# A change to a kernel

A Trainium2 kernel in raw Bass. Each change is traced through the code before it is run; then its result is given, and at the end why.

## The inputs

From the reference program:

~~~python
D_MODEL = 1024
BATCH = 1
SEQ = 1024
DEPTH = 2
DEC_BATCH = 8
DEC_SEQ = 4
PAST_LEN = 8192
PAGE_SIZE = 128
MIX_WIDTH = D_MODEL
MLA_DIM = MIX_WIDTH // 2
RWKV_DIM = MIX_WIDTH // 4
CONV_DIM = MIX_WIDTH - MLA_DIM - RWKV_DIM
MLA_HEADS = 8
MLA_V_DIM = MLA_DIM // MLA_HEADS
MLA_NOPE_DIM = 64
MLA_ROPE_DIM = 32
MLA_Q_RANK = 192
MLA_KV_RANK = 128
ROPE_THETA = 10000.0
ATTN_SCALE = (MLA_NOPE_DIM + MLA_ROPE_DIM) ** -0.5
Q_BLOCK = 128
RWKV_HEAD_DIM = 64
RWKV_HEADS = RWKV_DIM // RWKV_HEAD_DIM
DECAY_LORA = 64
ICLR_LORA = 64
GATE_LORA = 128
GN_EPS = 64e-5
CONV_WIDTH = 3
MLA_PROJ = MLA_Q_RANK + MLA_KV_RANK + MLA_ROPE_DIM
RWKV_PROJ = 3 * RWKV_DIM + DECAY_LORA + ICLR_LORA + GATE_LORA
CONV_PROJ = 3 * CONV_DIM
IN_COLS = MLA_PROJ + RWKV_PROJ + CONV_PROJ
N_GROUPS = 4
EXPERTS_PER_GROUP = 8
N_EXPERTS = N_GROUPS * EXPERTS_PER_GROUP
TOP_K = 2
EXPERT_FF = 256
MOE_BLOCK = 128
ALPHA = (2 * DEPTH) ** 0.25
BETA = (8 * DEPTH) ** -0.25
LN_EPS = 1e-5
RMS_EPS = 1e-6
~~~

The reference program's inputs, by name, type and shape:

~~~text
x_prompt: float32 [1, 1024, 1024]
x_sample: float32 [8, 4, 1024]
cache_ckv: float32 [2, 640, 128, 128]
cache_krope: float32 [2, 640, 128, 32]
state_wkv: float32 [2, 8, 4, 64, 64]
state_shift: float32 [2, 8, 1024]
state_conv: float32 [2, 8, 2, 256]
page_table: int32 [8, 64]
ln_in_g: float32 [1024]
ln_in_b: float32 [1024]
w_in: float32 [2, 1024, 2144]
g_qn: float32 [2, 192]
w_uq: float32 [2, 192, 8, 96]
g_kvn: float32 [2, 128]
w_uk: float32 [2, 128, 8, 64]
w_uv: float32 [2, 128, 8, 64]
mu_shift: float32 [2, 1024]
w0: float32 [2, 256]
w_decay: float32 [2, 64, 256]
a0: float32 [2, 256]
w_iclr: float32 [2, 64, 256]
w_gate_out: float32 [2, 128, 256]
k_k: float32 [2, 256]
k_a: float32 [2, 256]
r_k: float32 [2, 4, 64]
lnx_g: float32 [2, 256]
lnx_b: float32 [2, 256]
conv_w: float32 [2, 3, 256]
w_out: float32 [2, 1024, 1024]
ln1_g: float32 [2, 1024]
ln1_b: float32 [2, 1024]
w_group_router: float32 [2, 1024, 4]
b_group_router: float32 [2, 4]
w_expert_router: float32 [2, 1024, 32]
b_expert_router: float32 [2, 32]
w_exp_gate: float32 [2, 32, 1024, 256]
w_exp_up: float32 [2, 32, 1024, 256]
w_exp_down: float32 [2, 32, 256, 1024]
ln2_g: float32 [2, 1024]
ln2_b: float32 [2, 1024]
~~~

## The kernel

This version passes the check below. Parts that the changes do not touch are left out, as marked.

~~~python
from contextlib import ExitStack
import math
import numpy as np
import concourse.bass as bass
from concourse import mybir
F32 = mybir.dt.float32
I32 = mybir.dt.int32
ACT = mybir.ActivationFunctionType
ALU = mybir.AluOpType
AX = mybir.AxisListType
ds = bass.ds
L, D, P = 2, 1024, 128
SEQ, NB, NT = 1024, 8, 4
NPT = SEQ // P
TILES = NPT + 1
# ... lines 16 to 20 left out
MLA = QR + KR + RR
# ... lines 22 to 27 left out
NE, FF, BLK = 32, 256, 64
# ... lines 29 to 32 left out
SKIP = L * NE * P
# ... lines 34 to 53 left out
C_REV = C_ROWM + NB
C_VALID = C_REV + NE
C_PMOD = C_VALID + TILES
C_MH = C_PMOD + 1
C_OWN, C_TO_A = C_MH + 1, C_MH + 1 + NE
# ... lines 59 to 61 left out
C_QUAD = C_SEG4 + WS
C_END = C_QUAD + 1
NCB = -(-TOK // BLK)
Q_COL, Q_BLK, Q_FIRST = 0, P, P + NCB - 1
Q_TOK = Q_FIRST + NE
Q_END = Q_TOK + 2 * TILES
# ... lines 68 to 78 left out
R_END = 868
# ... lines 80 to 131 left out
        self.sem, self.count, self.made = sem, {}, 0
    def plan(self, stage, steps):
        for s in steps:
            assert (stage, s) not in self.count, (stage, s)
            self.count[stage, s] = len(self.count) + 1
    def at(self, stage, step):
        return self.count[stage, step]
    def mark(self, stage, step):
        self.made += 1
        assert self.count[stage, step] == self.made, (stage, step, self.count[stage, step], self.made)
        return 1
# ... lines 143 to 171 left out
def plan(T):
    heads, three = range(NH), range(3)
    T["dve"].plan("init", ["zero", "idx"])
    for l in range(L + 1):
# ... lines 176 to 198 left out
        for i, j in zip(order, order[1:]):
# ... lines 200 to 203 left out
            if i == NPT:
# ... lines 205 to 207 left out
                for n, side in (("pe_a", PE_S0), ("act_a", ACT_S0), ("dve_a", DVE_S0), ("pool_a", POOL_S0)):
                    for step in side:
                        T[n].plan(("a", l, i if step[0] == "1" else j), [step[1:]])
                continue
            if i:
                for n, own in (("pe_a", PE_A), ("act_a", ACT_A), ("dve_a", DVE_A)):
                    for step in own:
                        T[n].plan(("a", l, i - 1 if step[0] == "1" else i), [step[1:]])
            for n, seam in (("pe_a", PE_SEAM), ("act_a", ACT_SEAM), ("dve_a", DVE_SEAM), ("pool_a", POOL_SEAM)):
                for step in seam:
                    t = i if step[0] == "1" else j
                    if t is not None:
                        T[n].plan(("a", l, t), [step[1:]])
# ... lines 221 to 227 left out
        for i in range(NPT + 1):
            if i:
                two = i > 4
                pts = [[f"pt{h}.0"] + ([f"pt{h}.1"] if two else []) for h in heads]
                if i == NPT:
                    T["pe_b"].plan(("att", l, i - 1), ["s0"])
                    T["pe_b"].plan(("satt", l, i - 1), PE_SATT[-1:])
                T["pe_b"].plan(("att", l, i - 1), ["s0", "s1"][i == NPT:] + sum([pts[h] + ([f"s{h + 2}"] if h + 2 < NH else []) + ([f"pv{h // 2}"] if h % 2 else [])
# ... lines 236 to 238 left out
                else:
                    begun = ["p0", "pt0.0", "p1"] + pts[0][1:] + sum([[f"p{h + 1}"] + pts[h] for h in (1, 2)], [])
                T["act_b"].plan(("att", l, i - 1), begun + sum([([f"p{h + 1}"] if h + 1 < NH else []) + pts[h] for h in range(3, NH)], []) + ["R"])
                T["dve_b"].plan(("att", l, i - 1), [f"s{h}" for h in heads] + ["rden", "a"])
            if i < NPT:
# ... lines 244 to 249 stand in the diff
                T["pe"].plan(("lg", l, n - 1), ["xT"])
# ... lines 251 to 263 stand in the diff
        T["pe"].plan(("moe", l), ["gu0"])
        T["act"].plan(("moe", l), ["gu0"])
        T["dve"].plan(("moe", l), ["xT0", "xT1", "hid0", "xT2"])
        for p in range(NE):
            T["pe"].plan(("moe", l), ([f"dn{p - 1}"] if p else []) + [f"hT{p}"] + ([f"gu{p + 1}"] if p + 1 < NE else []))
            T["act"].plan(("moe", l), ([f"dn{p - 1}"] if p else []) + [f"hT{p}"] + ([f"gu{p + 1}"] if p + 1 < NE else []))
            T["dve"].plan(("moe", l), ([f"yb{p - 1}"] if p else []) + ([f"hid{p + 1}"] if p + 1 < NE else []) + ([f"xT{p + 3}"] if p + 3 < NE else []))
# ... lines 271 to 273 left out
def build(nc, a, o, scratch):
    with ExitStack() as ctx:
        def sem(name):
            return ctx.enter_context(nc.semaphore(name))
        T = {n: Track(sem(n + "_done")) for n in "pe act dve pool pe_a act_a dve_a pool_a pe_b act_b dve_b pe_s act_s dve_s".split()}
        plan(T)
        pe_m, act_m, dve_m, pool_m, pe_a, act_a, dve_a, pool_a, pe_b, act_b, dve_b, pe_s, act_s, dve_s = T.values()
# ... lines 281 to 294 left out
        def sb(name, shape, dt=F32, scope=ctx):
            return scope.enter_context(nc.sbuf_tensor(name, shape, dt))
        cst = sb("cst", [P, C_END])
        ident, ones = cst[:, C_ID:C_ID + P], cst[:, C_ONES:C_ONES + P]
        vec, vech, omu = sb("vec", [P, V_END]), sb("vech", [P, 6]), sb("omu", [P, 8])
        rows = sb("rows", [P, R_END])
        carry, xss, cvss, shp, cvs = sb("carry", [P, 16]), sb("xss", [P, 8, WS]), sb("cvss", [P, 6, WS]), sb("shp", [P, 8, WS]), sb("cvs", [P, 96])
        gates, m8, den, rden, negm = sb("gates", [P, 2, TILES]), sb("m8", [P, 8]), sb("den", [P, 8]), sb("rden", [P, 8]), sb("negm", [P, 8])
# ... lines 303 to 306 left out
        dga = sb("dga", [P, 2 * TILES], I32)
        idall = sb("idall", [P, 4 * NE], I32)
        rowA, offA = sb("rowA", [P, NE], I32), sb("offA", [1, NE], I32)
        erow = sb("erow", [P, 1])
        bns, lnt = sb("bns", [P, 2, 12]), sb("lnt", [P, 2, 4])
        with ExitStack() as s:
            c_a, c_b, c_x, c_h = ([sb(f"c_{n}{u}", [P, D], scope=s) for u in three] for n in "abxh")
# ... lines 314 to 316 left out
            stage, mst = [sb(f"stage{u}", [P, 512], scope=s) for u in range(5)], [sb(f"mst{u}", [P, MLA], scope=s) for u in range(2)]
# ... lines 318 to 340 left out
        with ExitStack() as s:
            w_out = sb("w_out", [P, 8, D], scope=s)
            o_mixT, o_h = ([sb(f"o_{n}{u}", [P, D], scope=s) for u in three] for n in ("mixT", "h"))
            o_x, o_xT, lnr1 = sb("o_x", [P, D], scope=s), sb("o_xT", [P, D], scope=s), sb("lnr1", [P, 2 * D], scope=s)
            wr, lg = sb("wr", [P, 8, 36], scope=s), sb("lg", [P, TILES, 36], scope=s)
            r_t = [sb(f"r_t{k}", [P, 288], scope=s) for k in range(12)]
            r_pos, r_cnt, r_n64 = sb("r_pos", [P, 14 * TILES], scope=s), sb("r_cnt", [P, NE, NCB], scope=s), sb("r_n64", [P, 2 * TILES, NCB - 1], scope=s)
            r_k, r_col = sb("r_k", [P, 2 * TILES, NE], scope=s), sb("r_col", [P, 2 * TILES, P], scope=s)
            r_own, rcst = sb("r_own", [P, 2 * TILES, NE], scope=s), sb("rcst", [P, Q_END], scope=s)
            r_e, r_sum = sb("r_e", [P, 2, TILES * NE], scope=s), sb("r_sum", [P, TILES, NE], scope=s)
            r_who = sb("r_who", [P, NE, NE], scope=s)
            r_part, r_g = sb("r_part", [P, 4 * P], scope=s), sb("r_g", [P, 36 + 5 * TILES], scope=s)
        with ExitStack() as s:
            xb = [sb(f"xb{k}", [P, D], scope=s) for k in range(2)]
# ... lines 355 to 360 left out
        X = [grams[:, 512 * k:512 * k + 512].rearrange("p (h t) -> p h t", h=4) for k in range(10)]
# ... lines 362 to 383 left out
        ps = ctx.enter_context(nc.psum_tensor("ps", [P, 4096], F32))
        pA, pB, pC, pD = (ps[:, 1024 * k:1024 * k + 1024] for k in range(4))
        bank = [ps[:, 512 * k:512 * k + 512] for k in range(8)]
        K, Q = bank[:4], bank[4:]
        K01, K23 = ps[:, 0:1024], ps[:, 1024:2048]
# ... lines 389 to 405 left out
        def _(sp):
# ... lines 407 to 417 left out
            def load_state(l):
                for dst, src in ((vec[:], "vec"), (shp[:].rearrange("p f t -> p (f t)"), "shp"), (cvs[:], "cvs")):
                    sp.dma_start(dst, a[src][l]).then_inc(state_in, 16)
                sp.dma_start(rows[:], a["rows"][l:l + 1].to_broadcast([P, R_END])).then_inc(state_in, 16)
            def load_norm(l):
                if l:
                    sp.wait_ge(act_m.sem, act_m.at(("moe", l - 1), f"dn{NE - 1}"))
# ... lines 425 to 427 left out
                sp.dma_start(lnr[:], a[gb[0]][gb[1]:gb[1] + 1].to_broadcast([P, 2 * D])).then_inc(lnr_in, 16)
# ... lines 429 to 436 left out
            def store_feature(l, g, f):
# ... lines 438 to 440 left out
                sp.dma_start(pd[f * P:f * P + P, LEAD + 512 * g:LEAD + 512 * g + 512], stage[n % 4][:]).then_inc(pd_out[n % 4], 16)
            def store_rows_in(l, t):
                W = P if t < NPT else WS
                sp.wait_ge(act_m.sem, act_m.at(("proj", l), f"M{t}"))
# ... lines 445 to 473 left out
            def store_cache(l, i):
                W = WS if i == NPT else P
                sp.wait_ge(dve_a.sem, dve_a.at(("a", l, i), "rows"))
# ... lines 477 to 498 left out
            def load_w_out(l, k):
                sp.dma_start(w_out[:, k, :], a["w_out"][l][:, D * k:D * k + D]).then_inc(w_out_s[OUT_PLACE[k]], 16)
# ... lines 501 to 512 left out
            def first_experts(l):
# ... lines 514 to 520 left out
                sp.wait_ge(pe_m.sem, pe_m.at(("out", l, TILES - 1), "q1"))
                load_gu(l, 3)
                load_dn(l, 3)
                sp.wait_ge(pe_m.sem, pe_m.at(("lg", l, TILES - 1), "lg"))
# ... lines 525 to 535 left out
            sp.dma_start(cst[:], a["cst"]).then_inc(consts_in, 16)
            sp.dma_start(flat(pidx), a["pidx"]).then_inc(consts_in, 16)
            for l in range(L):
# ... lines 539 to 547 left out
                if l == 0:
                    sp.wait_ge(dve_m.sem, dve_m.at("init", "zero"))
                    for q in range(2):
                        sp.dma_start(mixd[NPT][:, 512 * q:512 * q + 512], stage[4][:]).then_inc(zero_out, 16)
                    sp.dma_start(pd.rearrange("(f p) t -> p f t", p=P)[:, :, 0:LEAD], stage[4][:, 0:NF * LEAD].rearrange("p (f t) -> p f t", f=NF)).then_inc(zero_out, 16)
# ... lines 553 to 586 left out
                sp.dma_start(lnr1[:], a["ln1"][l:l + 1].to_broadcast([P, 2 * D])).then_inc(ln1_in, 16)
                sp.dma_start(flat(wr), a["wr"][l]).then_inc(ln1_in, 16)
                for n, i in enumerate(OUT_ORDER):
                    u = n % 3
                    if n >= 3:
                        sp.wait_ge(pe_m.sem, pe_m.at(("out", l, n - 3), "q1"))
# ... lines 593 to 607 left out
                sp.dma_start(rcst[:], a["rcst"]).then_inc(rcst_in, 16)
# ... lines 609 to 620 left out
        def _(pool):
# ... lines 622 to 624 left out
            def ln_root(stage):
                pool.wait_ge(dve_m.sem, dve_m.at(stage, "v"))
                rsqrt(lnt[:, stage[2] % 2, 2:3], [P, 1]).then_inc(pool_m.sem, pool_m.mark(stage, "rstd"))
# ... lines 628 to 668 left out
            def rows_in(l, p):
                if p >= 2:
                    pool.wait_ge(dve_m.sem, dve_m.at(("moe", l), f"xT{p - 2}"))
                for q in four:
                    pool.indirect_dma_start(xb[p % 2][:, 256 * q:256 * q + 256], None, x_quarters, bass.IndirectOffsetOnAxis(ap=idall[:, NE * q + p:NE * q + p + 1], axis=0),
                                            bounds_check=4 * TOK - 1, oob_is_err=False).then_inc(xb_in[p % 2], 16)
            def fetch(dst, src, row, p, in_):
                pool.indirect_dma_start(dst, None, src, bass.IndirectOffsetOnAxis(ap=row[:, p:p + 1], axis=0),
                                        bounds_check=SKIP - 1, oob_is_err=False).then_inc(in_, 16)
            w_gu, w_dn = (a[w].rearrange("e p n -> (e p) n") for w in ("w_gu", "w_dn"))
            def guA(l, p):
                if p >= A_SLOTS:
                    pool.wait_ge(pe_m.sem, pe_m.at(("moe", l), f"gu{p - A_SLOTS}"))
                fetch(wA[p % A_SLOTS][:, 0:4096], w_gu, rowA, p, guA_in[p % A_SLOTS])
            def dnA(l, p):
                if p >= A_SLOTS:
                    pool.wait_ge(pe_m.sem, pe_m.at(("moe", l), f"dn{p - A_SLOTS}"))
                fetch(wA[p % A_SLOTS][:, 4096:SLOT], w_dn, rowA, p, dnA_in[p % A_SLOTS])
            def gather(l, t):
                if t >= 3:
                    pool.wait_ge(dve_m.sem, dve_m.at(("norm", l, t - 3), "v"))
                for k, c in enumerate((c_a, c_b)):
                    pool.indirect_dma_start(c[t % 3][:], None, ybd[:], bass.IndirectOffsetOnAxis(ap=dga[:, TILES * k + t:TILES * k + t + 1], axis=0)).then_inc(ya_in[t % 3], 16)
            for t in range(TILES):
                ln_root(("norm", 0, t))
            for l in range(L):
# ... lines 695 to 700 left out
                for i in range(NPT):
                    later_pages(l, i)
                    if i + 1 < NPT:
                        row_root(l, i + 1)
                        first_pages(l, i + 1)
                        key_root(l, i + 1)
# ... lines 707 to 712 stand in the diff
                pool.wait_ge(dve_m.sem, dve_m.at(("route", l), "rows"))
                guA(l, 0)
                rows_in(l, 1)
                guA(l, 1)
                dnA(l, 0)
                for p in range(2, NE):
# ... lines 719 to 730 left out
        def _(pe):
            def tr(out, in_, w=P):
                s = w if isinstance(w, slice) else slice(0, w)
# ... lines 734 to 736 left out
            def transposed_rows(l, t):
                W = P if t < NPT else WS
                pe.wait_ge(dve_m.sem, dve_m.at(("norm", l, t), "x"))
                if t >= 2:
                    pe.wait_ge(act_m.sem, act_m.at(("proj", l), f"h{t - 2}"))
                elif l:
                    pe.wait_ge(act_m.sem, act_m.at(("moe", l - 1), f"dn{NE - 1}"))
# ... lines 744 to 747 left out
            def feature(l, g, f):
                n = g * NF + f
                if n >= 2:
                    g2, f2 = divmod(n - 2, NF)
                    evicted = dve_m if f2 < 8 else act_m
                    pe.wait_ge(evicted.sem, evicted.at(("proj", l), f"F{g2}.{f2}"))
                if f == 0:
                    pe.wait_ge(act_m.sem, act_m.at(("proj", l), f"h{4 * g + 3}"))
# ... lines 756 to 760 left out
            def latent_rows(l, t):
                if t >= 2:
                    pe.wait_ge(act_m.sem, act_m.at(("proj", l), f"M{t - 2}"))
# ... lines 764 to 768 left out
                if t < 4:
                    pe.wait_ge(act_m.sem, act_m.at(("proj", l), f"h{t}"))
# ... lines 771 to 774 left out
            def sample_features(l):
                pe.wait_ge(act_m.sem, act_m.at(("proj", l), "h8"))
                pe.wait_ge(act_m.sem, act_m.at(("proj", l), f"F1.{NF - 2}"))
# ... lines 778 to 782 left out
            def sample_features_T(l):
                pe.wait_ge(act_m.sem, act_m.at(("proj", l), "Ft"))
# ... lines 785 to 815 left out
            class Tile:
# ... lines 817 to 825 left out
                def done(self, m, step):
                    m.then_inc(pe_a.sem, pe_a.mark(self.k, step))
# ... lines 828 to 852 left out
                def mlaT(self):
                    W = self.W
                    out = Q[0] if self.seam else K[0]
                    pe.wait_ge(dve_a.sem, dve_a.at(self.k, "rows"))
                    if self.i == 0:
                        pe.wait_ge(act_a.sem, act_a.at(("a", self.l, NPT), "wt"))
                    elif self.seam:
                        pe.wait_ge(dve_b.sem, dve_b.at(("satt", self.l, self.i - 1), "s3"))
# ... lines 861 to 965 left out
                def sq(self, r):
# ... lines 967 to 972 left out
                    x, xT = (gD, gDT) if r % 2 == 0 else (gX, gXT)
# ... lines 974 to 1072 left out
                def mixT(self):
                    W = self.W
                    pe.wait_ge(dve_a.sem, dve_a.at(self.k, "yn"))
                    last = self.i + 1 == NPT
# ... lines 1077 to 1082 left out
            class Att:
                def __init__(self, l, i):
                    self.l, self.i, self.k, self.nk = l, i, ("att", l, i), i + 1
                def done(self, m, step):
                    m.then_inc(pe_b.sem, pe_b.mark(self.k, step))
# ... lines 1088 to 1134 left out
            class Sample:
# ... lines 1136 to 1138 left out
                def done(self, m, step):
                    m.then_inc(pe_b.sem, pe_b.mark(self.k, step))
# ... lines 1141 to 1181 left out
            class Nothing:
# ... lines 1183 to 1192 left out
                def q(self):
                    pe.wait_ge(dve_b.sem, dve_b.at(("satt", self.att.l, NB - 1), "s3"))
# ... lines 1195 to 1323 left out
            class Output:
# ... lines 1325 to 1344 left out
                    if k == 7:
                        m.then_inc(pe_m.sem, pe_m.mark(("out", l, n), f"q{q}"))
                    if r == 15 and n:
                        self.logits(n - 1)
                    self.at += 1
                def products(self, count):
# ... lines 1351 to 1371 stand in the diff
                k = ("sfin", l)
                out = Output(l)
                def done(m, step):
                    m.then_inc(pe_s.sem, pe_s.mark(k, step))
                out.products(2)
                t.s(1)
# ... lines 1378 to 1407 left out
                rank, chosen, before = Q[0], r_t[4], flat(r_sum)
                pe.wait_ge(dve_m.sem, dve_m.at(("route", l), "E6"))
                mm(rank[:, 0:7 * NE], cst[:, C_LT:C_LT + P], chosen[:, 0:7 * NE], True, False)
# ... lines 1411 to 1413 left out
                pe.wait_ge(dve_m.sem, dve_m.at(("route", l), "E7"))
                mm(rank[:, 8 * NE:9 * NE], cst[:, C_LT:C_LT + P], chosen[:, 8 * NE:9 * NE], True, False)
                mm(rank[:, 8 * NE:9 * NE], ones, before[:, 8 * NE:9 * NE], False, True)
                mm(rank[:, 7 * NE:8 * NE], ones, before[:, 7 * NE:8 * NE], True, False)
                mm(Q[1][:, 64:64 + NE], ones, before[:, 7 * NE:8 * NE], True, False)
                pe.wait_ge(dve_m.sem, dve_m.at(("route", l), "E8"))
                mm(rank[:, 7 * NE:8 * NE], cst[:, C_LT:C_LT + P], chosen[:, 7 * NE:8 * NE], False, True)
                mm(Q[1][:, 64:64 + NE], ones, chosen[:, 7 * NE:8 * NE], False, True).then_inc(pe_m.sem, pe_m.mark(("route", l), "rank"))
                for c in range(2 * TILES):
                    g = 32 * (c % 4)
                    if c in (0, 8):
                        pe.wait_ge(dve_m.sem, dve_m.at(("route", l), f"oh{c // 8}"))
                    m = mm(Q[2][g:g + 32, 0:P], r_own[:, c, :], r_col[:, c, :], c < 4, c >= 2 * TILES - 4)
                m.then_inc(pe_m.sem, pe_m.mark(("route", l), "part"))
                pe.wait_ge(dve_m.sem, dve_m.at(("route", l), "part"))
                for q in four:
                    m = mm(Q[3][:, 32 * q:32 * q + 32], r_part[:, P * q:P * q + P], cst[:, C_SEL4:C_SEL4 + 32], True, True)
                m.then_inc(pe_m.sem, pe_m.mark(("route", l), "ids"))
            def experts(l):
# ... lines 1433 to 1435 left out
                def gu(p, at):
                    pe.wait_ge(dve_m.sem, dve_m.at(k, f"xT{p}"))
# ... lines 1438 to 1449 left out
                def dn(p, at):
                    pe.wait_ge(act_m.sem, act_m.at(k, f"hT{p}"))
                    if p:
                        pe.wait_ge(act_m.sem, act_m.at(k, f"dn{p - 1}"))
# ... lines 1454 to 1462 left out
                pe.wait_ge(dve_m.sem, dve_m.at(("route", l), "rows"))
# ... lines 1464 to 1484 left out
        def _(act):
            def cp(out, in_):
                return act.activation(out, in_, ACT.Copy)
# ... lines 1488 to 1492 left out
            def scaled(l, t):
                act.wait_ge(x_in[t % 3], 16 * (l * 3 + t // 3 - 1))
                act.activation(c_x[t % 3][:], c_x[t % 3][:], ACT.Copy, scale=ALPHA).then_inc(act_m.sem, act_m.mark(("norm", l, t), "ax"))
# ... lines 1496 to 1500 left out
            def transposed_rows(l, t):
# ... lines 1502 to 1507 left out
                m.then_inc(act_m.sem, act_m.mark(("proj", l), f"h{t}"))
            def conv_feature(l, g, f):
# ... lines 1510 to 1512 left out
                cp(stage[n % 4][:], bank[4 + n % 2]).then_inc(act_m.sem, act_m.mark(("proj", l), f"F{g}.{f}"))
            def latent_rows(l, t):
# ... lines 1515 to 1517 left out
                cp(mst[t % 2][:W], bank[6 + t % 2][:W, 0:MLA]).then_inc(act_m.sem, act_m.mark(("proj", l), f"M{t}"))
            def sample_features(l):
# ... lines 1520 to 1524 left out
                m.then_inc(act_m.sem, act_m.mark(("proj", l), "Ft"))
            def sample_features_T(l):
# ... lines 1527 to 1532 left out
                cp(cvss[:, 4:6], v3(bank[3], 2, WS)).then_inc(act_m.sem, act_m.mark(("proj", l), "Fs"))
# ... lines 1534 to 1578 left out
            class Tile:
# ... lines 1580 to 1587 left out
                def done(self, m, step):
                    m.then_inc(act_a.sem, act_a.mark(self.k, step))
# ... lines 1590 to 1704 left out
            class Att:
                def __init__(self, l, i):
                    self.l, self.i, self.k, self.nk = l, i, ("att", l, i), i + 1
                def done(self, m, step):
                    m.then_inc(act_b.sem, act_b.mark(self.k, step))
# ... lines 1710 to 1723 left out
            class Sample:
                def __init__(self, l, b):
                    self.l, self.b, self.k = l, b, ("satt", l, b)
                def done(self, m, step):
                    m.then_inc(act_b.sem, act_b.mark(self.k, step))
# ... lines 1729 to 1852 left out
                b.keys(13)
                b.keys(14)
                b.keys(15)
                seam(y, b)
            class Output:
                def __init__(self, l):
# ... lines 1859 to 1868 stand in the diff
                    cp(lg[:, i, :], K[2][:, 0:36]).then_inc(act_m.sem, act_m.mark(("out", l, n), "lg"))
                def upto(self, made):
                    while self.at < 2 * TILES:
                        n, q = divmod(self.at, 2)
                        if made < 16 * n + (32 if q else 29):
                            break
# ... lines 1875 to 1900 left out
            def output(l):
                k = ("route", l)
                act.wait_ge(dve_m.sem, dve_m.at(k, "E8"))
                act.activation(r_g[:, 0:36], r_g[:, 0:36], ACT.Exp).then_inc(act_m.sem, act_m.mark(k, "e1"))
                act.activation(r_g[:, 72:81], r_g[:, 72:81], ACT.Exp).then_inc(act_m.sem, act_m.mark(k, "e2"))
            def experts(l):
                k = ("moe", l)
                def gu(p):
                    act.wait_ge(pe_m.sem, pe_m.at(k, f"gu{p}"))
                    act.activation(gt[:], pB[:, 0:256], ACT.Tanh, scale=0.5).then_inc(act_m.sem, act_m.mark(k, f"gu{p}"))
                def hT(p):
                    act.wait_ge(pe_m.sem, pe_m.at(k, f"hT{p}"))
                    cp(hidT[:], pC[:, 0:256]).then_inc(act_m.sem, act_m.mark(k, f"hT{p}"))
                def dn(p):
                    act.wait_ge(pe_m.sem, pe_m.at(k, f"dn{p}"))
                    act.wait_ge(yb_out, 16 * (l * NE + p))
                    cp(yb[:, 512:1024], pD[:, 512:1024]).then_inc(act_m.sem, act_m.mark(k, f"dn{p}"))
                def store(p):
                    act.wait_ge(dve_m.sem, dve_m.at(k, f"yb{p}"))
                    act.wait_ge(act_m.sem, act_m.at(k, f"dn{p}"))
# ... lines 1921 to 1952 left out
        def _(dve):
            def tt(out, x, y, op):
                return dve.tensor_tensor(out, x, y, op)
            def variance(stage, x):
                u = stage[2] % 2
                for q in range(2):
                    dve.bn_stats(bns[:, u, 6 * q:6 * q + 6], x[:, 512 * q:512 * q + 512])
                dve.drain()
                dve.bn_aggr(lnt[:, u, 0:2], bns[:, u, :])
                dve.drain()
                dve.tensor_scalar(lnt[:, u, 2:3], lnt[:, u, 1:2], 1e-5, None, ALU.add).then_inc(dve_m.sem, dve_m.mark(stage, "v"))
            def normalized(stage, x, out, g):
                u = stage[2] % 2
# ... lines 1966 to 1971 stand in the diff
                u = t % 3
                if t == 0:
                    dve.wait_ge(lnr_in, 16 * (l + 1))
                dve.wait_ge(y_out[u], 16 * (3 * l + t // 3))
                if l < L and t >= 3:
                    dve.wait_ge(pe_m.sem, pe_m.at(("proj", l), f"h{t - 3}"))
                normalized(("norm", l, t), x_rows(l, t), c_h[u], lnr)
            def norm_v(l, t):
# ... lines 1980 to 1982 left out
                else:
                    dve.wait_ge(ya_in[u], 32 * (3 * (l - 1) + t // 3 + 1))
                    dve.wait_ge(act_m.sem, act_m.at(("norm", l, t), "ax"))
                    for k, c in enumerate((c_a, c_b)):
                        dve.scalar_tensor_tensor(c_x[u][:], c[u][:], gates[:, k, t:t + 1], c_x[u][:], ALU.mult, ALU.add)
# ... lines 1988 to 1995 left out
            def shift_feature(l, g, f):
                n = g * NF + f
                src, dst = bank[4 + n % 2], stage[n % 4]
# ... lines 1999 to 2007 left out
            def sample_features(l):
                dve.wait_ge(act_m.sem, act_m.at(("proj", l), "Fs"))
# ... lines 2010 to 2046 left out
            class Tile:
# ... lines 2048 to 2055 left out
                def done(self, m, step):
                    m.then_inc(dve_a.sem, dve_a.mark(self.k, step))
# ... lines 2058 to 2072 left out
                def rows(self):
# ... lines 2074 to 2266 left out
                def conv_sample(self):
# ... lines 2268 to 2270 left out
                    s4 = cvs[:].rearrange("p (f b t) -> p f b t", f=2, b=NB)
# ... lines 2272 to 2346 left out
            class Att:
# ... lines 2348 to 2358 left out
                def rden(self):
                    dve.wait_ge(act_b.sem, act_b.at(self.k, f"p{NH - 1}"))
                    dve.reciprocal(rden[:], den[:]).then_inc(dve_b.sem, dve_b.mark(self.k, "rden"))
                def a(self):
                    dve.wait_ge(act_b.sem, act_b.at(self.k, "R"))
                    dve.wait_ge(mixA_out, 16 * (self.l * NPT + self.i))
                    tt(mixA[:].rearrange("p f t -> p (f t)"), Q[3], R_sb, ALU.mult).then_inc(dve_b.sem, dve_b.mark(self.k, "a"))
# ... lines 2366 to 2417 left out
            class Nothing:
# ... lines 2419 to 2426 left out
                def rows(self):
# ... lines 2428 to 2564 left out
            def choose(l, m, n, step=None):
# ... lines 2566 to 2569 left out
                best, one, two, last = (s[:, TILES * k + i:TILES * k + i + w] for k in range(4))
                apart = s[:, TILES * 4 + i:TILES * 4 + i + w]
                g4, oh4 = (x[:, 4 * i:4 * (i + w)].rearrange("p (i g) -> p i g", g=4) for x in (r_g, r_t[2]))
# ... lines 2573 to 2584 left out
                dve.wait_ge(act_m.sem, act_m.at(("out", l, n - 1), "lg"))
# ... lines 2586 to 2596 left out
                dve.tensor_reduce(one, el, AX.X, ALU.max)
# ... lines 2598 to 2601 left out
                dve.tensor_reduce(two, w1, AX.X, ALU.max)
# ... lines 2603 to 2605 left out
                if i == NPT:
                    valid = cst[:, C_VALID + i:C_VALID + i + 1]
# ... lines 2608 to 2613 left out
                for j in range(m, min(n, TILES - 1)):
                    dve.drain()
                    done = tt(r_sum[:, OUT_ORDER[j + 1], :], r_sum[:, OUT_ORDER[j], :], r_t[4][:, NE * OUT_ORDER[j]:NE * OUT_ORDER[j] + NE], ALU.add)
                if step:
                    done.then_inc(dve_m.sem, dve_m.mark(("route", l), step))
            class Output:
                def __init__(self, l):
                    self.l, self.at = l, 0
                def residual(self, n, q):
# ... lines 2623 to 2626 left out
                    s = slice(512 * q, 512 * q + 512)
                    dve.scalar_tensor_tensor(o_h[u][:, s], o_h[u][:, s], ALPHA, K[q], ALU.mult, ALU.add)\
                        .then_inc(dve_m.sem, dve_m.mark(("out", l, n), f"h{q}"))
                def norm(self, n):
# ... lines 2631 to 2636 left out
                    if n:
                        dve.wait_ge(pe_m.sem, pe_m.at(("lg", l, n - 1), "xT"))
                    normalized(("out", l, n), o_h[u], o_x, lnr1)
                def upto(self, made):
                    while self.at < 2 * TILES and 8 * self.at + 8 <= made:
                        n, q = divmod(self.at, 2)
# ... lines 2643 to 2650 stand in the diff
            def last_slot(l, w, t):
                k = ("sfin", l)
                out = Output(l)
                def done(m, step):
                    m.then_inc(dve_s.sem, dve_s.mark(k, step))
                def across(x):
# ... lines 2657 to 2659 left out
                def spread(x):
                    return x.unsqueeze(1).to_broadcast([8, 4, 32])
# ... lines 2662 to 2666 left out
                dve.tensor_reduce(sfm[:, 32:64], across(total), AX.X, ALU.add)
                dve.drain()
                dve.reciprocal(sfm[:, 32:64], sfm[:, 32:64])
# ... lines 2670 to 2674 left out
                done(tt(selw[:], cst[:, C_SEL4:C_SEL4 + 32].unsqueeze(1).to_broadcast([P, NB, 32]), bc(K[3][:, 256:264], [P, NB, 32]), ALU.mult), "sel")
# ... lines 2676 to 2684 left out
                t.rden()
                out.upto(4 + 8 * (LAST1 + LAST2))
                t.a()
                out.upto(16 * TILES)
            def route(l):
                k_ = ("route", l)
# ... lines 2691 to 2698 stand in the diff
                k_of, n64, base, late, col, page, left = (r_pos[:, 2 * TILES * k:2 * TILES * k + 2 * TILES] for k in range(7))
                spots = r_e[:].rearrange("p k (i e) -> p (k i) e", e=NE)
                wide, blocks = [P, 2 * TILES, NE], rcst[:, Q_BLK:Q_BLK + NCB - 1]
                def by_expert(x):
                    return x.unsqueeze(1).to_broadcast(wide)
                dve.wait_ge(pe_m.sem, pe_m.at(k_, "rank"))
                tt(r_k[:].rearrange("p (k i) e -> p k i e", k=2), r_e[:].rearrange("p k (i e) -> p k i e", e=NE),
                   Q[0][:, 0:TILES * NE].rearrange("p (i e) -> p i e", i=TILES).unsqueeze(1).to_broadcast([P, 2, TILES, NE]), ALU.mult)
                tt(r_cnt[:, :, 0:NCB - 2], bc(total, [P, NE, NCB - 2]), blocks[:, 1:].unsqueeze(1).to_broadcast([P, NE, NCB - 2]), ALU.is_gt)
                dve.drain()
                dve.tensor_reduce(k_of, r_k[:], AX.X, ALU.add)
                dve.tensor_reduce(more, r_cnt[:, :, 0:NCB - 2], AX.X, ALU.add)
                dve.tensor_scalar(free, total, float(BLK), None, ALU.is_le)
                dve.drain()
                tt(r_n64[:], bc(k_of, [P, 2 * TILES, NCB - 1]), blocks.unsqueeze(1).to_broadcast([P, 2 * TILES, NCB - 1]), ALU.is_ge)
                dve.tensor_tensor_scan(till, ones[:, 0:NE], more, 0.0, ALU.mult, ALU.add)
                dve.tensor_tensor_scan(nth, ones[:, 0:NE], free, 0.0, ALU.mult, ALU.add)
                dve.drain()
                dve.tensor_reduce(n64, r_n64[:], AX.X, ALU.add)
                tt(before, till, more, ALU.subtract)
                tt(spot, nth, free, ALU.mult)
                dve.drain()
                tt(r_k[:], spots, by_expert(before), ALU.mult)
                dve.tensor_scalar(spot, spot, 1.0, None, ALU.add)
                dve.tensor_scalar(late, n64, 2.0, None, ALU.is_ge)
                dve.scalar_tensor_tensor(col, n64, -float(BLK), k_of, ALU.mult, ALU.add)
                dve.tensor_scalar(page, n64, 0.0, float(BLK), ALU.is_equal, ALU.mult)
                dve.drain()
                dve.tensor_reduce(base, r_k[:], AX.X, ALU.add)
                tt(col, col, page, ALU.add)
# ... lines 2729 to 2731 left out
                tt(spots, spots, bc(left, wide), ALU.mult)
# ... lines 2733 to 2735 left out
                tt(r_k[:], by_expert(spot), bc(base, wide), ALU.is_equal)
                dve.drain()
                tt(spots, spots, r_k[:], ALU.add)
                dve.drain()
                tt(r_own[:], spots, bc(rcst[:, Q_TOK:Q_END], wide), ALU.mult)
                for k, (c, e) in enumerate(((0, 8), (8, 2 * TILES))):
# ... lines 2742 to 2760 stand in the diff
                who, has = (r_t[9][:, NE * k:NE * k + NE] for k in range(2))
                dve.tensor_reduce(who, r_who[:], AX.X, ALU.add)
                dve.tensor_scalar(has, nth, till[:, NE - 1:NE], None, ALU.is_le)
                dve.drain()
                dve.wait_ge(pe_m.sem, pe_m.at(k_, "ids"))
                dve.tensor_scalar(idall[:], Q[3][:, 0:4 * NE], 4.0, cst[:, C_QUAD:C_QUAD + 1], ALU.mult, ALU.add).then_inc(dve_m.sem, dve_m.mark(k_, "ids"))
                dve.tensor_reduce(page, r_k[:], AX.X, ALU.add)
                tt(has, has, free, ALU.mult)
                dve.scalar_tensor_tensor(who, who, float(P), erow[:].to_broadcast([P, NE]), ALU.mult, ALU.add)
                dve.drain()
                tt(dga[:], page, col, ALU.add)
                tt(nth, has, cst[:, C_TO_A:C_TO_A + NE], ALU.mult)
                dve.tensor_scalar(has, has, -float(SKIP), float(SKIP), ALU.mult, ALU.add)
                dve.tensor_scalar(erow[:], erow[:], float(NE * P), None, ALU.add)
# ... lines 2775 to 2780 stand in the diff
                    dve.wait_ge(act_m.sem, act_m.at(k, f"gu{p}"))
                    dve.scalar_tensor_tensor(gt[:], gt[:], 1.0, pB[:, 0:256], ALU.add, ALU.mult)
                    dve.drain()
                    dve.scalar_tensor_tensor(hid[:], gt[:], 0.5, pB[:, 256:512], ALU.mult, ALU.mult).then_inc(dve_m.sem, dve_m.mark(k, step))
                def rows_of(p):
                    dve.wait_ge(pe_m.sem, pe_m.at(k, f"dn{p}"))
                    dve.wait_ge(yb_out, 16 * (l * NE + p))
                    dve.tensor_copy(yb[:, 0:512], pD[:, 0:512]).then_inc(dve_m.sem, dve_m.mark(k, f"yb{p}"))
                def xT(p):
# ... lines 2790 to 2792 left out
                    dve.transpose(xbT[p % 2][:].rearrange("p (c i t) -> p i c t", c=8, i=4), xb[p % 2][:].rearrange("p (i c t) -> p i c t", c=8, i=4)).then_inc(dve_m.sem, dve_m.mark(k, f"xT{p}"))
                xT(0)
                xT(1)
                hidden(0, "hid0")
                xT(2)
                for p in range(NE):
# ... lines 2799 to 2802 left out
                    if p + 3 < NE:
                        xT(p + 3)
                rows_of(NE - 1)
            dve.memset(stage[4][:], 0.0).then_inc(dve_m.sem, dve_m.mark("init", "zero"))
# ... lines 2807 to 2809 left out
            dve.tensor_copy(erow[:], cst[:, C_ROW:C_ROW + 1])
            dve.drain()
            dve.tensor_scalar(flat_idx, flat_idx, cst[:, C_PMOD:C_PMOD + 1], None, ALU.add).then_inc(dve_m.sem, dve_m.mark("init", "idx"))
            for l in range(L):
# ... lines 2814 to 2819 left out
                route(l)
# ... lines 2821 to 2825 left out
def layout(I):
    g = {k: np.asarray(v) for k, v in I.items()}
    A = {}
    x = np.zeros((TILES * P, D), np.float32)
# ... lines 2830 to 2905 left out
~~~

## The check

Each version is built for the chip and then run in the instruction-level simulator with its race detector on. The run must end, and the outputs must be finite and agree with the reference within bounds. A version can fail by a data race, a semaphore race, a deadlock, NaN or inf, wrong values, a read of memory that it has not written, or a refusal by the build. The simulator fills memory that was never written with NaN and refuses most reads of bytes that still belong to an earlier tile. The race detector takes semaphore waits and drains, with what follows from them, as order. Queue order serves between TensorE's matmuls and transposes, except in the row-tile case below; on another engine it does not order a compute instruction's write after an earlier compute instruction's read, whatever the distance. It also counts as data races, when nothing orders them, two engines on one PSUM bank and 32-partition quadrant, reads included; two matmuls from different row tiles of one tiling mode into one bank and quadrant; and two Pool instructions in which different Q7 cores both read or both write the same 16 partitions, the cores being counted from each operand's start partition. A wait on an engine's compute instruction covers its earlier compute instructions. Most reads of SBUF or PSUM bytes last written under another tensor's name are refused, padding included.

## Change 1, to the kernel above

~~~diff
--- before.py
+++ after.py
@@ -244,6 +244,7 @@
                 T["pe_b"].plan(("satt", l, i), PE_SATT if i + 1 < NPT else PE_SATT[:-1])
                 T["act_b"].plan(("satt", l, i), ACT_SATT)
                 T["dve_b"].plan(("satt", l, i), DVE_SATT)
+        last = TILES - 1
         for n in range(TILES):
             T["pe"].plan(("out", l, n), ["q0"])
             if n:
@@ -251,13 +252,14 @@
             T["pe"].plan(("out", l, n), ["q1"])
             if n:
                 T["pe"].plan(("lg", l, n - 1), ["lg"])
-            T["act"].plan(("out", l, n), ["xT", "lg"])
+            T["act"].plan(("out", l, n), (["xT0"] if n == last else []) + ["xT", "lg"])
             T["dve"].plan(("out", l, n), ["h0"])
             if n == TILES - 1:
                 T["dve"].plan(("route", l), ["E6"])
-            T["dve"].plan(("out", l, n), ["h1", "v", "x"])
+            T["dve"].plan(("out", l, n), ["h1", "v"] + (["x0"] if n == last else []) + ["x"])
             T["pool"].plan(("out", l, n), ["rstd"])
-        T["pe"].plan(("lg", l, NPT), ["xT", "lg"])
+        T["pool"].plan(("route", l), ["clear"])
+        T["pe"].plan(("lg", l, last), ["xT0", "xT", "lg"])
         T["pe"].plan(("route", l), ["rank", "part", "ids"])
         T["act"].plan(("route", l), ["e1", "e2"])
         T["dve"].plan(("route", l), ["E7", "E8", "oh0", "oh1", "part", "ids", "rows"])
@@ -707,6 +709,10 @@
                     head_root(l, i)
                 for i in range(TILES):
                     ln_root(("out", l, i))
+                pool.wait_ge(pe_m.sem, pe_m.at(("out", l, TILES - 1), "q1"))
+                pool.memset(xb[0][:], 0.0)
+                pool.memset(xb[1][:], 0.0).then_inc(pool_m.sem, pool_m.mark(("route", l), "clear"))
+                pool.wait_ge(pool_m.sem, pool_m.at(("route", l), "clear"))
                 pool.wait_ge(dve_m.sem, dve_m.at(("route", l), "ids"))
                 pool.wait_ge(x_out, 16 * TILES * (l + 1))
                 rows_in(l, 0)
@@ -1351,21 +1357,26 @@
                     for _ in range(min(count, 16 * TILES - self.at)):
                         self.product()
                 def turned(self, n):
-                    l = self.l
-                    pe.wait_ge(dve_m.sem, dve_m.at(("out", l, n), "x"))
+                    l, last = self.l, n == TILES - 1
+                    pe.wait_ge(dve_m.sem, dve_m.at(("out", l, n), "x0" if last else "x"))
                     if n:
                         pe.wait_ge(act_m.sem, act_m.at(("out", l, n - 1), "lg"))
                     else:
                         pe.wait_ge(act_s.sem, act_s.at(("sfin", l), "a"))
                     for k in range(8):
+                        if last and k == 4:
+                            m.then_inc(pe_m.sem, pe_m.mark(("lg", l, n), "xT0"))
+                            pe.wait_ge(dve_m.sem, dve_m.at(("out", l, n), "x"))
                         m = tr(K23[:, k * P:k * P + P], o_x[:, k * P:k * P + P])
                     m.then_inc(pe_m.sem, pe_m.mark(("lg", l, n), "xT"))
                 def logits(self, n):
-                    l = self.l
-                    pe.wait_ge(act_m.sem, act_m.at(("out", l, n), "xT"))
+                    l, last = self.l, n == TILES - 1
+                    pe.wait_ge(act_m.sem, act_m.at(("out", l, n), "xT0" if last else "xT"))
                     if n == 0:
                         pe.wait_ge(ln1_in, 32 * (l + 1))
                     for k in range(8):
+                        if last and k == 4:
+                            pe.wait_ge(act_m.sem, act_m.at(("out", l, n), "xT"))
                         m = mm(K[2][:, 0:36], o_xT[:, k * P:k * P + P], wr[:, k, :], k == 0, k == 7)
                     m.then_inc(pe_m.sem, pe_m.mark(("lg", l, n), "lg"))
             def last_slot(l, w, t):
@@ -1859,10 +1870,15 @@
                     self.l, self.at = l, 0
                 def turned(self, n):
                     l, i = self.l, OUT_ORDER[n]
+                    if n == TILES - 1:
+                        for q, step in enumerate(("xT0", "xT")):
+                            act.wait_ge(pe_m.sem, pe_m.at(("lg", l, n), step))
+                            cp(o_xT[:, 512 * q:512 * q + 512], K[2 + q]).then_inc(act_m.sem, act_m.mark(("out", l, n), step))
                     act.wait_ge(dve_m.sem, dve_m.at(("out", l, n), "x"))
                     act.dma_start(xd[i * P:i * P + P], o_x[:]).then_inc(x_out, 16)
-                    act.wait_ge(pe_m.sem, pe_m.at(("lg", l, n), "xT"))
-                    cp(o_xT[:], K23).then_inc(act_m.sem, act_m.mark(("out", l, n), "xT"))
+                    if n < TILES - 1:
+                        act.wait_ge(pe_m.sem, pe_m.at(("lg", l, n), "xT"))
+                        cp(o_xT[:], K23).then_inc(act_m.sem, act_m.mark(("out", l, n), "xT"))
                 def logits(self, n):
                     l, i = self.l, OUT_ORDER[n]
                     act.wait_ge(pe_m.sem, pe_m.at(("lg", l, n), "lg"))
@@ -1966,6 +1982,12 @@
                 dve.wait_ge(pool_m.sem, pool_m.at(stage, "rstd"))
                 dve.scalar_tensor_tensor(out[:], x[:], lnt[:, u, 0:1], g[:, 0:D], ALU.subtract, ALU.mult)
                 dve.drain()
+                if stage[0] == "out" and stage[2] == TILES - 1:
+                    for q, step in enumerate(("x0", "x")):
+                        s = slice(512 * q, 512 * q + 512)
+                        dve.scalar_tensor_tensor(out[:, s], out[:, s], lnt[:, u, 2:3], g[:, D + 512 * q:D + 512 * q + 512], ALU.mult, ALU.add)\
+                            .then_inc(dve_m.sem, dve_m.mark(stage, step))
+                    return
                 dve.scalar_tensor_tensor(out[:], out[:], lnt[:, u, 2:3], g[:, D:2 * D], ALU.mult, ALU.add)\
                     .then_inc(dve_m.sem, dve_m.mark(stage, "x"))
             def norm_x(l, t):
@@ -2643,8 +2665,10 @@
                         self.residual(n, q)
                         if (n, q) == (5, 0):
                             choose(self.l, 0, 4)
+                        if (n, q) == (7, 0):
+                            choose(self.l, 4, 6)
                         if (n, q) == (8, 0):
-                            choose(self.l, 4, 7, "E6")
+                            choose(self.l, 6, 7, "E6")
                         if q:
                             self.norm(n)
                         self.at += 1
@@ -2691,8 +2715,6 @@
                 total = Q[1][:, 64:64 + NE]
                 choose(l, 7, 8, "E7")
                 choose(l, 8, 9, "E8")
-                dve.memset(xb[0][:], 0.0)
-                dve.memset(xb[1][:], 0.0)
                 dve.wait_ge(rcst_in, 16 * (l + 1))
                 more, till, free, nth = (r_t[10][:, NE * k:NE * k + NE] for k in range(4))
                 before, spot = (r_t[11][:, NE * k:NE * k + NE] for k in range(2))
@@ -2742,19 +2764,6 @@
                     tt(r_col[:, c:e, :], bc(col[:, c:e], [P, e - c, P]), rcst[:, Q_COL:Q_COL + P].unsqueeze(1).to_broadcast([P, e - c, P]), ALU.is_equal)\
                         .then_inc(dve_m.sem, dve_m.mark(k_, f"oh{k}"))
                 tt(r_who[:], till.unsqueeze(1).to_broadcast([P, NE, NE]), bc(nth, [P, NE, NE]), ALU.is_lt)
-                g4 = r_g[:, 0:36].rearrange("p (i g) -> p i g", g=4)
-                s0, s1, s2, s3, s4 = (r_g[:, 36 + 9 * k:45 + 9 * k] for k in range(5))
-                dve.wait_ge(act_m.sem, act_m.at(k_, "e2"))
-                dve.tensor_reduce(s0, g4, AX.X, ALU.add)
-                dve.tensor_scalar(s1, s4, 1.0, None, ALU.add)
-                dve.drain()
-                tt(s0, s0, s1, ALU.mult)
-                dve.drain()
-                dve.reciprocal(s2, s0)
-                dve.drain()
-                tt(gates[:, 0, :], s2, cst[:, C_VALID:C_VALID + TILES], ALU.mult)
-                dve.drain()
-                tt(gates[:, 1, :], gates[:, 0, :], s4, ALU.mult)
                 dve.wait_ge(pe_m.sem, pe_m.at(k_, "part"))
                 dve.tensor_copy(r_part[:].rearrange("p (q r t) -> p q r t", q=4, r=4), Q[2][:, 0:P].rearrange("p (q t) -> p q t", q=4).unsqueeze(2).to_broadcast([P, 4, 4, 32])).then_inc(dve_m.sem, dve_m.mark(k_, "part"))
                 tt(r_k[:], spots, by_expert(rcst[:, Q_FIRST:Q_FIRST + NE]), ALU.mult)
@@ -2775,6 +2784,19 @@
                 dve.drain()
                 tt(offA[:], nth[0:1], cst[0:1, C_OWN:C_OWN + NE], ALU.add)
                 tt(rowA[:], who, has, ALU.add).then_inc(dve_m.sem, dve_m.mark(k_, "rows"))
+                g4 = r_g[:, 0:36].rearrange("p (i g) -> p i g", g=4)
+                s0, s1, s2, s3, s4 = (r_g[:, 36 + 9 * k:45 + 9 * k] for k in range(5))
+                dve.wait_ge(act_m.sem, act_m.at(k_, "e2"))
+                dve.tensor_reduce(s0, g4, AX.X, ALU.add)
+                dve.tensor_scalar(s1, s4, 1.0, None, ALU.add)
+                dve.drain()
+                tt(s0, s0, s1, ALU.mult)
+                dve.drain()
+                dve.reciprocal(s2, s0)
+                dve.drain()
+                tt(gates[:, 0, :], s2, cst[:, C_VALID:C_VALID + TILES], ALU.mult)
+                dve.drain()
+                tt(gates[:, 1, :], gates[:, 0, :], s4, ALU.mult)
             def experts(l):
                 k = ("moe", l)
                 def hidden(p, step):
~~~

### Trace

1. Hunks in order.
- Plan: `last` = 8; act gains `xT0` for n=8, dve gains `x0`, pool gains ("route", l) `clear`, and pe's ("lg", l, last) gains `xT0`.
- Pool: waits for out 8 `q1`, memsets xb[0] and xb[1], marks and waits on `clear`.
- PE `turned`/`logits`: for n=8 each is split after k=3 (K23, o_x, o_xT, K[2]).
- ACT `turned`: for n=8 there are two half copies from K[2] and K[3], ahead of the x DMA.
- DVE `normalized`: for out 8 the last operation is in halves.
- DVE `upto`: choose(4,7) becomes choose(4,6) at (7,0) and choose(6,7,"E6") at (8,0).
- DVE route: both xb memsets are removed, and the gates block moves from before `part` to after `rows`.

2. Do the marks match the plan? PE at n=8 plans out 8 q0, lg 7 xT, out 8 q1, lg 7 lg, then lg 8 xT0, xT, lg. The code for `turned(8)` marks `xT0` at k=4 on the `m` of k=3, then `xT`, and `logits(8)` marks `lg`. ACT runs xT0, xT, lg, and the route's e1, e2 follow. DVE runs h0, E6, h1, v, x0, x, then E7. Pool runs nine `rstd`, then `clear`. `at(` values are taken by name, so shifted counts follow. All agree.

3. Does the split of tile 8 form a cycle?
- DVE x0 lets PE do k=0..3 into K23 columns 0..511, which is bank 2, and mark xT0.
- PE then waits for DVE x, which DVE issues next with no new wait.
- ACT waits xT0, copies K[2] to o_xT[0:512], marks xT0, then waits PE xT. PE marks that at the end of `turned`, before any wait in `logits`.
- `logits(8)` waits ACT xT0, runs k=0..3, waits ACT xT, runs k=4..7.
- The x DMA comes after both copies and still has its wait on `x`. No cycle.

4. Are there bank conflicts? While ACT reads K[2], PE transposes into K[3], bank 3. While ACT reads K[3], PE's logits write K[2][:, 0:36]. The K[2] read is finished by `pe.wait_ge(... "xT0" if last ...)`. ACT's K[3] copy starts after PE xT, which covers all transposes. The first write of bank 2 follows act lg 7, which covers the copy of tile 7 as well. These are different banks each time, and nothing opens a second group in bank 2 between k=3 and k=4.

5. What of o_xT and o_x? ACT's first half overwrites what logits(7) read. PE's xT0 is later than lg 7 on PE, so the wait covers those reads. DVE's second half writes o_x[:, 512:1024] while PE reads 0:512, so the bytes are disjoint. The two half operations use lnt and lnr1 columns D+0..511 and D+512..1023, covering D:2D exactly. The drain ahead of them orders the in-place read.

6. Does choose(4,6) wait on something too late? It waits ACT lg of tile 5. PE makes logits(5) at r=15 of tile 6, product 112. DVE reaches (7,0) at made = 120, and q0 of tile 7 needs product 120. ACT's bound for logits(5) is 16*5+32 = 112. choose(0,4) at (5,0) has the numbers 80 against 88, the same distance, computed here rather than assumed. Tile order from the rank matmuls is 0..6, 8, 7. So choose(4,6) takes i=4, w=2 and choose(6,7) takes i=6, w=1, both contiguous. r_sum goes 4→5, 5→6, then 6→8, with `dve.drain()` before each. E6 sits on the last of these and covers the earlier ones. The middle lines of choose are left out; nothing printed makes w=1 or 2 special, and choose(7,8) already has w=1.

7. Does the Pool memset touch live bytes? xb opens its scope as w_out opens its own, so xb[0] and xb[1] (8192 bytes) lie over the front of w_out (32768 bytes). The last reader of w_out is PE's out 8 q1, which Pool waits for. The w_out loads were waited for by PE before those reads. Pool has SBUF write access, fp32, all 128 partitions, and each core writes its own partitions.

8. Does the memset precede the gathers? Pool waits on its own `clear` before `rows_in(l, 0)`. Both memsets are covered, as the mark is on the second and the Trainium skill (GPSIMD Engine Reference) makes the completion semaphore the thing that gates. DVE's xT reads come after xb_in, so rows skipped by bounds hold bytes already written under the name xb. There is no deadlock: rstd 8 already needs v of tile 8, which needs q1.

9. The moved gates block: what went with it? It held `dve.wait_ge(act_m.sem, act_m.at(k_, "e2"))`. Formerly `rows` implied that r_g had been read out and that ACT had finished with it; now it does not. Who acts after `rows`? Pool issues `guA(l, 0)`, `guA(l, 1)` and `dnA(l, 0)` into wA slots of the expert scope, which overlays the output scope.

10. Where is r_g? It is the last tensor of the output scope. w_out to lnr1 take 73728 bytes. wr, lg and r_t bring 90000. With NCB = 17, the rest up to r_part reaches 118032, so r_g covers about 118032..118356. A slot is 4096 columns of gu plus dn from 4096 to SLOT, about 24576 bytes. If about 23 KiB of small tensors precede the slots, r_g lies in the dn part of the fourth slot. Lines 355 to 360, which place wA and the other slots, are left out, so this cannot be fixed.

11. Which fetches are unordered with the block? Only those before the first wait on an xT. `rows_in(l, 2)` waits `xT0`, and DVE issues xT(0) after the gates block, so all later Pool loads behind that wait are ordered. The exposed ones are gu of slots 0 and 1 and dn of slot 0. A placement with A slot 1 last in the 72..120 KiB region puts r_g under dn of slot 1, most likely behind the xT0 wait. SP's tail of first_experts is also left out, so a load keyed to `rows` there cannot be excluded.

12. Are the gate values still right? r_g is not written by DVE between its old and new place in printed lines. Its internal drains moved with it. gates is read only in the next norm, well after drains in experts. dga, rowA and offA do not use s0..s4 or `gates`.

13. Weighing: counts, banks, halves, choose split and clearing all close. The riskiest access is the read of r_g after `rows` against the wA fetches; the line that closes it for later slots is `pool.wait_ge(dve_m.sem, dve_m.at(("moe", l), f"xT{p - 2}"))`. For the first three fetches it rests on unseen placement. The forecast is a pass, with a data race on r_g as the main alternative.

Verdict before the run: it passes the check (chance of passing: 62 in 100).

### Result

The version failed with a data race.

~~~text
RaceCondition: Single-core race (core 0)
READ(r_who) without proper synchronization with prior op WRITE(r_who) which is DVE instruction #1781, but this READ is only synchronized with DVE instructions through #1780.
Prior Instruction I-30090 : DVE TensorTensor out=[dt.float32@r_who_set:[[1024, 128], [1, 1024]]] in=[dt.float32@r_t10_set+32:[[288, 128], [0, 32], [1, 32]], dt.float32@r_t10_set+96:[[288, 128], [1, 32], [0, 32]]] op=AluOpType.is_lt 
Current Instruction I-30094 : DVE TensorReduce out=[dt.float32@r_t9_set:[[288, 128], [1, 32]]] in=[dt.float32@r_who_set:[[1024, 128], [32, 32], [1, 32]]] op=AluOpType.add axis=AxisListType.X 
~~~

## Trying a fix

The message says that the DVE TensorReduce `dve.tensor_reduce(who, r_who[:], AX.X, ALU.add)` reads r_who with order only through DVE #1780, while the `is_lt` write of r_who is #1781. That write follows the `oh1` mark, and the wait on PE `part` reaches back only to such marks. The moved gates block held four drains between write and read; without it no drain is left there. A repair has to supply a wait that covers the write, or an explicit drain. Right behind the write it also precedes the wait for `part`, and the block stays after `rows`. Other readers there (spots, r_k, till, nth) keep drains of their own. The moved block has no drain at its new end: its last reads of r_g are followed by the experts without one, so one goes there too, as a precaution.

~~~diff
--- before.py
+++ after.py
@@ -2765,4 +2765,5 @@
                         .then_inc(dve_m.sem, dve_m.mark(k_, f"oh{k}"))
                 tt(r_who[:], till.unsqueeze(1).to_broadcast([P, NE, NE]), bc(nth, [P, NE, NE]), ALU.is_lt)
+                dve.drain()
                 dve.wait_ge(pe_m.sem, pe_m.at(k_, "part"))
                 dve.tensor_copy(r_part[:].rearrange("p (q r t) -> p q r t", q=4, r=4), Q[2][:, 0:P].rearrange("p (q t) -> p q t", q=4).unsqueeze(2).to_broadcast([P, 4, 4, 32])).then_inc(dve_m.sem, dve_m.mark(k_, "part"))
@@ -2798,4 +2799,5 @@
                 dve.drain()
                 tt(gates[:, 1, :], gates[:, 0, :], s4, ALU.mult)
+                dve.drain()
             def experts(l):
                 k = ("moe", l)
~~~

The first drain orders the r_who write before its reduction, and the second settles the gates block before the experts write over that scope. Neither drain carries a mark, so no count moves, and neither can block. The remaining risk is a fault hidden so far: Pool's `guA(l, 0)`, `guA(l, 1)` and `dnA(l, 0)` wait only for `rows` and may lie over r_g, which the block now reads afterwards. The slot placement is left out, so a pass is only somewhat likelier than not. Chance of passing: 64 in 100.

The patched version passed the check.

The run confirms that the added order removes the reported race and that no other shows in the check. The patch was not run on a chip. The drain behind the `r_who` write cures the fault. The one behind the gates block was never tried alone, and its need is a guess at the left-out placement. The three A fetches do not "wait only for `rows`": Pool has also waited for `x_out`.

## Why change 1 failed

The rule is the check's: waits and drains give order, and DVE queue order does not cover this read after a write. Before the change the gates block's drains supplied it.

Harm on a chip is not settled. The Trainium skill's VectorE page calls a same-engine read after write unsafe without a semaphore, but its measured stale reads went away with one intervening DVE operation, and two intervene here, in other shapes.

The trace in hindsight. Step 12 went wrong. It said "Its internal drains moved with it" and asked only whether the gate values stayed right. It assumed that the drains served only the block's own chain.

Step 9 asked of the moved block "what went with it?" and listed only the `e2` wait, then followed `r_g` towards Pool fetches. The check to add was to read on at the old place, from `tt(r_who[:], ...)` to the next `dve.drain()`, and to pair each write with each read met on the way.

The second suspicion, `r_g` read after `rows` beside the first wA fetches, is not touched by the patch: a drain behind the block does not hold back Pool, which waits for `rows`. The check did not object to it. The byte sums of step 10 and the product counts of step 6 recount correctly.

To carry over. When a block that contains drains is moved or removed on VectorE, check each access before its old place against each later access to the same bytes, where at least one of the two writes, and find a remaining drain or a wait whose chain includes the earlier access. A wait on another engine covers only the VectorE instructions up to those that the other engine had waited for, directly or through a third engine.
